# A change to a kernel

A Trainium2 kernel in Tile for eight cores. Each change is traced through the code before it is run; then its result is given, and at the end why.

## The inputs

From the reference program:

~~~python
D_MODEL = 2048
BATCH = 1
SEQ = 256
DEPTH = 2
HEAD_DIM = 128
BRANCH_HEADS = 4
BRANCH_WIDTH = BRANCH_HEADS * HEAD_DIM
N_BRANCH = 4
A_KV_HEADS = 2
A_HALF_WINDOW = 128
B_WIN_ROWS = 8
B_WIN_COLS = 16
C_PATTERNS = ((128, 1), (512, 4), (2048, 16))
C_GROUPS = len(C_PATTERNS)
C_KV_HEADS = BRANCH_HEADS
D_KV_HEADS = 2
GRID_W = 64
ROPE_THETA = 10000.0
Q_BLOCK = 128
NORM_EPS = 1e-6
F32 = jnp.float32
IN_SPLITS = (
    BRANCH_WIDTH, A_KV_HEADS * HEAD_DIM, A_KV_HEADS * HEAD_DIM, BRANCH_WIDTH,
    BRANCH_WIDTH, BRANCH_WIDTH, BRANCH_WIDTH, BRANCH_WIDTH,
    C_GROUPS * BRANCH_WIDTH, C_KV_HEADS * HEAD_DIM, C_KV_HEADS * HEAD_DIM, BRANCH_WIDTH,
    BRANCH_WIDTH, D_KV_HEADS * HEAD_DIM, D_KV_HEADS * HEAD_DIM, BRANCH_WIDTH,
    N_BRANCH * D_MODEL,
)
IN_WIDTH = sum(IN_SPLITS)
IN_OFFSETS = tuple(int(o) for o in np.cumsum(IN_SPLITS)[:-1])
kernel_name = 'hybrid_gated_four_mixer_encoder'
_drawn_inputs = setup_float32
def setup_float32(seed: int = 0) -> dict:
    key = jax.random.key(0)
    ks = jax.random.split(key, 11)
    nrm = jax.random.normal
    return {
        'x': nrm(ks[0], (BATCH, SEQ, D_MODEL), F32),
        'norm_g': 1.0 + 0.02 * nrm(ks[1], (DEPTH, D_MODEL), F32),
        'w_in': nrm(ks[2], (DEPTH, D_MODEL, IN_WIDTH), F32) * D_MODEL ** -0.5,
        'gate_b': 0.1 * nrm(ks[3], (DEPTH, N_BRANCH, D_MODEL), F32),
        'a_sink': 0.5 * nrm(ks[4], (DEPTH, BRANCH_HEADS), F32),
        'b_rpb': 0.1 * nrm(ks[5], (DEPTH, BRANCH_HEADS, 2 * B_WIN_ROWS - 1, 2 * B_WIN_COLS - 1), F32),
        'd_q_norm': 1.0 + 0.02 * nrm(ks[6], (DEPTH, HEAD_DIM), F32),
        'd_k_norm': 1.0 + 0.02 * nrm(ks[7], (DEPTH, HEAD_DIM), F32),
        'w_branch': nrm(ks[8], (DEPTH, N_BRANCH, BRANCH_WIDTH, D_MODEL), F32) * BRANCH_WIDTH ** -0.5,
        'w_out': nrm(ks[9], (DEPTH, D_MODEL, D_MODEL), F32) * D_MODEL ** -0.5,
        'final_norm_g': 1.0 + 0.02 * nrm(ks[10], (D_MODEL,), F32),
    }
def setup_float32(seed=0):
    import zlib
    import numpy as np
    out = dict(_drawn_inputs(seed))
    spreads = {}
    factors = {'norm_g': 8.0,
     'gate_b': 8.0,
     'a_sink': 8.0,
     'b_rpb': 6.749,
     'd_q_norm': 8.0,
     'd_k_norm': 8.0,
     'final_norm_g': 2.865}
    for name, (base, spread) in spreads.items():
        noise = np.random.default_rng([zlib.crc32(name.encode()), seed]).standard_normal(out[name].shape)
        drawn = base * np.exp(spread * noise) if base else spread * noise
        out[name] = __import__('jax').numpy.asarray(drawn.astype(out[name].dtype))
    for name, factor in factors.items():
        out[name] = (out[name] * factor).astype(out[name].dtype)
    return out
def setup_inputs():
    return {k: jnp.asarray(v).astype(jnp.bfloat16) for k, v in setup_float32(0).items()}
~~~

## The kernel

This version passes the check below. Parts that the changes do not touch are left out, as marked.

~~~python
import ml_dtypes
import numpy as np
import concourse.bass as bass
import concourse.tile as tile
from concourse import mybir
BF = mybir.dt.bfloat16
F16 = mybir.dt.float16
F32 = mybir.dt.float32
AF = mybir.ActivationFunctionType
ALU = mybir.AluOpType
AX = mybir.AxisListType
GROUP = [list(range(8))]
ALL = ("core_a", "core_b", "hbm")
SCALE = 128.0 ** -0.5
NEG = -1.0e30
ZMIN = -41.5
EPS = 1e-6
def input_shard_spec():
    return {
        "gate_b": (None, None, ALL),
        "w_branch": (None, None, None, ALL),
        "w_out": (None, None, ALL),
        "final_norm_g": (ALL,),
    }
# ... lines 25 to 52 left out
    col = t % 64
# ... lines 54 to 80 left out
def kernel(tc, ins, outs):
    nc = tc.nc
    x, w_in = ins["x"], ins["w_in"]
    V, S, P, T, Q = nc.vector, nc.scalar, nc.gpsimd, nc.tensor, nc.sync
# ... lines 85 to 88 left out
    mask_d = nc.inline_tensor(mask_np, name="kmask")
    pid = Q.snap(Q.partition_id())
# ... lines 91 to 95 left out
    own = Q.snap(pid * 256)
    ctb = Q.snap(t128 + 3584)
    def pick(c_off, t2_off):
        return Q.snap(c_off * not2 + t2_off * is2)
    import contextlib
    with contextlib.ExitStack() as st:
        cst = st.enter_context(tc.sbuf_pool(name="cst", bufs=1))
        wpl = st.enter_context(tc.sbuf_pool(name="wpl", bufs=1))
# ... lines 104 to 106 left out
        def pj(shape=(128, 256), dt=F32, name="pj"):
            t = psp.tile([128, 512], dt, name=name, tag="pj")
            return t[:, 0:256] if len(shape) == 2 else t[:].rearrange("p (a f) -> p a f", a=2)
        def pa(shape=(128, 512), dt=F32, name="pa"):
            return psa.tile(list(shape), dt, name=name, tag="pa")
        idb = cst.tile([128, 128], BF, name="idb")
        S.dma_start(out=idb[:], in_=eye_d[:, :])
        vg = cst.tile([16, 128], BF, name="vg")
        Q.dma_start(out=vg[:], in_=ins["norm_g"][0].rearrange("(k p) -> k p", p=128))
        ones = cst.tile([128, 128], F32, name="ones")
        onesb = cst.tile([128, 128], BF, name="onesb")
        V.memset(onesb[:], 1.0)
        V.memset(ones[:], 1.0)
        vr = cst.tile([40, 128], BF, name="vr")
        xs = cst.tile([128, 2, 2048], BF, name="xs", tag="big8")
        xv = x[0].rearrange("(b p) d -> p b d", p=128)
        W = {}
        loads = []
        gate_on = [None]
        def pace(d):
            for other in ([loads[-2]] if len(loads) >= 2 else []) + ([gate_on[0]] if gate_on[0] is not None else []):
                tc.add_manual_dep(d.ins, other.ins.name,
                                  mybir.DependencyInfo(mybir.DependencyClass.Sync, mybir.DependencyReason.DATA),
                                  reason="pace")
            loads.append(d)
        def fetch(w, c, src, h, paced):
            d = Q.dma_start(out=w[:, h, :, c], in_=src.rearrange("(r e p) c -> e p r c", e=2, p=128)[h])
            if paced:
                pace(d)
        def load_unit(l, key, off, paced=True):
            w = wpl.tile([128, 2, 8, 128], BF, name=f"w{key}{l}", tag="wu", bufs=6)
            for e in range(2):
                fetch(w, slice(0, 128), w_in[l, :, bass.ds(off, 128)], e, paced)
            W[l, key] = w
        def load_pair(l, key, off, paced=True):
            w = wpl.tile([128, 2, 8, 256], BF, name=f"w{key}{l}", tag="wp", bufs=6)
            for e in range(2):
                fetch(w, slice(0, 256), w_in[l, :, bass.ds(off, 256)], e, paced)
            W[l, key] = w
        def load_two(l, key, off0, off1, paced=True):
            w = wpl.tile([128, 2, 8, 256], BF, name=f"w{key}{l}", tag="wp", bufs=6)
            for i, o in enumerate((off0, off1)):
                for e in range(2):
                    fetch(w, slice(i * 128, (i + 1) * 128), w_in[l, :, bass.ds(o, 128)], e, paced)
            W[l, key] = w
        offs = {}
        offs["q0"] = pick(ctb, dd + p128 * 2)
        offs["k0"] = pick(ctb + 1536, dd + p128 + 512)
        offs["q1"] = pick(ctb + 512, dd + p128 * 2 + 128)
        offs["q2"] = pick(ctb + 1024, t128 + 1536)
        offs["k1"] = pick(t128 + 3072, t128 + 2048)
        offs["v0"] = pick(ctb + 2048, dd + p128 + 768)
        offs["v1"] = pick(Q.snap(((pid % 4) // 2) * 6656) + p128 * 2 + 1152, t128 + 2560)
        offs["z"] = pick(ctb + 2560, dd + p128 * 2 + 1024)
        for n in range(4):
            offs["g", n] = Q.snap(own + (8192 + n * 2048))
        def load_w_rest(l):
            wb = wpl.tile([128, 16, 256], BF, name=f"wb{l}", tag="wp", bufs=6)
            wbv = ins["w_branch"][l].rearrange("n (m p) d -> p (n m) d", p=128)
            for e in range(2):
                pace(Q.dma_start(out=wb[:, e * 8:e * 8 + 8], in_=wbv[:, e * 8:e * 8 + 8]))
            W[l, "wb"] = wb
            wo = wpl.tile([128, 2, 8, 256], BF, name=f"wo{l}", tag="wp", bufs=6)
            for e in range(2):
                fetch(wo, slice(0, 256), ins["w_out"][l], e, True)
            W[l, "wo"] = wo
        def load_x(c):
            Q.dma_start(out=xs[:, :, c * 512:(c + 1) * 512], in_=xv[:, :, c * 512:(c + 1) * 512])
        W[0, "q0"] = wpl.tile([128, 2, 8, 128], BF, name="wq00", tag="wu", bufs=6)
        for h in range(2):
            for c in ((0, 1, 2), (3,))[h]:
                load_x(c)
            fetch(W[0, "q0"], slice(0, 128), w_in[0, :, bass.ds(offs["q0"], 128)], h, False)
        for key in ("k0", "q1"):
            load_unit(0, key, offs[key], False)
        S.dma_start(out=vr[0:16, :], in_=ins["gate_b"][:, :, :].rearrange("l n (b p) -> (l n b) p", p=128))
        S.dma_start(out=vr[18:20, :], in_=ins["d_q_norm"][:, :])
        S.dma_start(out=vr[20:22, :], in_=ins["d_k_norm"][:, :])
        Q.dma_start(out=vr[16:18, :], in_=ins["norm_g"][1, bass.ds(own, 256)].rearrange("(k p) -> k p", p=128))
        load_unit(0, "k1", offs["k1"], False)
        tab = cst.tile([128, 1544], F32, name="tab")
        Q.dma_start(out=tab[:], in_=tab_d[bass.ds(pid, 1)].rearrange("o p w -> (o p) w"))
        vc = cst.tile([128, 40], F32, name="vc")
        hh = [cst.tile([128, 8, 256], F16, name=f"hh{i}", tag=f"hh{i}") for i in range(2)]
        hl = [cst.tile([128, 8, 256], F16, name=f"hl{i}", tag=f"hl{i}") for i in range(2)]
        ssq = cst.tile([128, 2], F32, name="ssq")
        g0c = cst.tile([128, 16], F32, name="g0c")
        warm = pj(name="warm")
        xts = {}
        def x_transpose(c):
            xts[c] = [pa([128, 4, 256], BF, name="xta"), psp.tile([128, 4, 256], BF, name="xtb", tag="pj")]
            for kk in (0, 2, 1, 3):
                for xt in xts[c]:
                    for b in range(2):
                        T.transpose(xt[:, kk, b * 128:(b + 1) * 128], xs[:, b, (c * 4 + kk) * 128:(c * 4 + kk + 1) * 128], idb[:])
        def x_split(ks):
            for k in ks:
                xa, xb = xts[k // 4]
                S.activation(hh[k // 8][:, k % 8], xa[:, k % 4], AF.Copy, scale=g0c[:, k:k + 1])
                V.scalar_tensor_tensor(hl[k // 8][:, k % 8], xb[:, k % 4], g0c[:, k:k + 1], hh[k // 8][:, k % 8], ALU.mult, ALU.subtract)
        def x_squares():
            for b in range(2):
                jk = wk.tile([128, 2048], BF, name="jk", tag="ev20", bufs=1)
                S.activation(jk[:], xs[:, b], AF.Square, accum_out=ssq[:, b:b + 1])
        ones16 = cst.tile([128, 128], F16, name="ones16")
        idf = tab[:, 1280:1408]
        perm = [tab[:, 0:128], tab[:, 128:256]]
        idh = cst.tile([128, 128], F16, name="idh")
        idr = cst.tile([128, 128], BF, name="idr")
        perm16 = cst.tile([128, 2, 128], F16, name="perm16")
        id5 = cst.tile([128, 128], F32, name="id5")
        col = lambda c: tab[:, 1408 + c:1409 + c]
        gbh = cst.tile([128, 16], F32, name="gbh")
        g1s = cst.tile([128, 2], F32, name="g1s")
        nc32 = cst.tile([128, 1], F32, name="nc32")
        g2s = cst.tile([128, 2], F32, name="g2s")
        sink, m2, gqs, tq = [], [], [], {}
        for key in ("q2",):
            load_unit(0, key, offs[key], False)
        load_two(0, "v", offs["v0"], offs["v1"], False)
        msk = cst.tile([128, 3, 2, 256], BF, name="msk")
        Q.dma_start(out=msk[:], in_=mask_d[bass.ds(pid, 1)].rearrange("o p s b k -> (o p) s b k"))
        rpb = ins["b_rpb"]
        bias = []
        for l in range(2):
            br = cst.tile([128, 2, 4, 64], BF, name=f"br{l}")
            for r in range(4):
                src = bass.AP(rpb.tensor if hasattr(rpb, "tensor") else rpb,
                              Q.snap((pid % 4) * 465 + (l * 1860 + (7 - r) * 31 + 15 - 63)),
                              [[1, 64], [31, 4], [1, 64]])
                Q.dma_start(out=br[(r % 2) * 64:(r % 2) * 64 + 64, r // 2], in_=src)
            bias.append(br)
        skr = cst.tile([128, 2, 2], BF, name="skr")
        Q.dma_start(out=skr[:], in_=bass.AP(ins["a_sink"].tensor if hasattr(ins["a_sink"], "tensor") else ins["a_sink"],
                                            Q.snap((pid % 2) * 2), [[0, 128], [4, 2], [1, 2]]))
        xo = cst.tile([128, 2, 256], BF, name="xo")
        Q.dma_start(out=xo[:], in_=xv[:, :, bass.ds(own, 256)])
        gfb = cst.tile([128, 256], BF, name="gfb")
        Q.dma_start(out=gfb[:], in_=ins["final_norm_g"][:].rearrange("(o d) -> o d", o=1).broadcast_to([128, 256]))
        load_unit(0, "z", offs["z"])
        for n in range(4):
            load_pair(0, f"g{n}", offs["g", n])
        load_w_rest(0)
        for key in ("q0", "k0", "q1", "k1"):
            load_unit(1, key, offs[key])
        def rope_tables(l):
            gq, gp = gqs[l]
            eng = P if l else V
            tabs = cst.tile([128, 4, 256], F32, name=f"rt{l}", tag="rt")
            for a in range(2):
                eng.tensor_scalar(tabs[:, 2 * a], tab[:, 256:512], gq[:, a:a + 1], None, ALU.mult)
                eng.tensor_scalar(tabs[:, 2 * a + 1], tab[:, 512:768], gp[:, a:a + 1], None, ALU.mult)
            return tabs
        def setup():
            vT = pa([128, 40], BF, name="vT")
            T.transpose(vT[:, 16:38], vr[0:22, :], idb[0:22, 0:22])
            V.tensor_copy(out=vc[:, 16:38], in_=vT[:, 16:38])
            V.memset(ones16[:], 256.0)
            V.tensor_copy(out=idh[:], in_=idf)
            V.tensor_copy(out=idr[:], in_=tab[:, 1416:1544])
            V.tensor_copy(out=perm16[:], in_=tab[:, 0:256].rearrange("p (a q) -> p a q", a=2))
            P.tensor_scalar(id5[:], idf, 1.0 / 32, None, ALU.mult)
            P.tensor_scalar(gbh[:], vc[:, 16:32], -1.0, None, ALU.mult)
            P.tensor_scalar(g1s[:], vc[:, 32:34], 1.0 / 16, None, ALU.mult)
            for l in range(2):
                sk = cst.tile([128, 3, 2], F32, name=f"sk{l}")
                V.memset(sk[:], NEG)
                for s in range(2):
                    for b in range(2):
                        V.tensor_scalar(sk[:, s, b:b + 1], skr[:, l, s:s + 1], col(5), col(6), ALU.mult, ALU.add)
                nsk = cst.tile([128, 3, 2], F32, name=f"nsk{l}")
                V.tensor_scalar(nsk[:], sk[:], -1.0, None, ALU.mult)
                sink.append((sk, nsk))
                mb = cst.tile([128, 2, 256], BF, name=f"mb{l}")
                P.tensor_scalar(mb[:], bias[l][:].rearrange("p b j k -> p b (j k)"), col(7), None, ALU.mult)
                P.tensor_tensor(out=mb[:], in0=mb[:], in1=msk[:, 2], op=ALU.add)
                m2.append(mb)
                gq = cst.tile([128, 2], F32, name=f"gq{l}")
                for a, r in enumerate((34 + l, 36 + l)):
                    V.tensor_scalar(gq[:, a:a + 1], vc[:, r:r + 1], col(3), col(4), ALU.mult, ALU.add)
                gp_ps = pa([128, 2], name="gp")
                T.matmul(gp_ps[:], lhsT=perm[0], rhs=gq[:], start=True, stop=True)
                gp = cst.tile([128, 2], F32, name=f"gpp{l}")
                V.tensor_copy(out=gp[:], in_=gp_ps[:])
                gqs.append((gq, gp))
            V.tensor_scalar(nc32[:], col(7), 1.0 / 32, None, ALU.mult)
            V.tensor_scalar(g2s[:], vc[:, 32:34], 2.0, None, ALU.mult)
            tq[0] = rope_tables(0)
        xoT = cst.tile([128, 2, 256], BF, name="xoT")
        xog = cst.tile([128, 2, 256], F32, name="xog", tag="jx")
        def residual():
            xo_ps = pa([128, 2, 256], BF, name="xops")
            for eb in range(2):
                for b in range(2):
                    T.transpose(xo_ps[:, eb, b * 128:(b + 1) * 128], xo[:, b, eb * 128:(eb + 1) * 128], idb[:])
            V.tensor_copy(out=xoT[:], in_=xo_ps[:])
            for eb in range(2):
                P.tensor_scalar(xog[:, eb], xoT[:, eb], g1s[:, eb:eb + 1], None, ALU.mult)
        def make_rstd(ss, scale, l):
            ms = wk.tile([128, 2], F32, name=f"ms{l}", tag="ms_", bufs=1)
            V.tensor_scalar(ms[:], ss, 1.0 / (2048 * scale), EPS / scale, ALU.mult, ALU.add)
            dg = wk.tile([128, 2, 128], F32, name=f"dg{l}", tag="dg_", bufs=1)
# ... lines 309 to 312 left out
            R = wk.tile([128, 256], F32, name=f"R{l}", tag="R_", bufs=1)
            S.activation(R[:], rp[:], AF.Ln)
            S.activation(R[:], R[:], AF.Exp, scale=-0.5)
            Ri = wk.tile([128, 256], F32, name=f"Ri{l}", tag="R2_", bufs=1)
            V.tensor_scalar(Ri[:], rp[:], col(1), None, ALU.mult)
            rc = wk.tile([128, 2], F32, name=f"rc{l}", tag="rc_", bufs=1)
# ... lines 319 to 321 left out
        def gather(cc, i, ev, send, pat):
            inc = cc.remote_dma_broadcast_einops(ev, send, remote_sem=cc.sems[i], repeat=pat)
            return lambda: cc.wait_inc(cc.sems[i], inc, acquire=[ev])
        def layer(l, hT, hL, hB, rstd, xres, exchange, before=None):
            lo = hL is not None
            QD = F32 if l == 0 else F16
            UD = F32 if l == 0 else F16
            SD = F16 if l == 0 else BF
            one_ = ones16 if l == 0 else onesb
            order = [*range(0, 16, 2), *range(1, 16, 2)] if l == 0 else list(range(16))
            def part(ps, w, h, src, c0=0, lo=False):
                for k in order[8 * h:8 * h + 8]:
                    T.matmul(ps, lhsT=w[:, k % 2, k // 2, c0:c0 + 128], rhs=src(k), start=(k == order[0] and src is hT),
                             stop=(k == order[-1] and (src is hL or not lo)))
            def unit(ps, w, c0, lo=False):
                for h in range(2):
                    for src in ((hT, hL) if lo else (hT,)):
                        part(ps, w, h, src, c0, lo)
            def new():
                return pj([128, 256], name="u")
            def rope_a(ps, key, kind):
                U = wk.tile([128, 256], UD, name=f"U{key}", tag="U", bufs=3)
                S.activation(U[:], ps[:], AF.Copy)
                sq = None
                if kind < 2:
                    sq = wk.tile([128, 256], SD, name=f"sq{key}", tag="sq", bufs=2)
                    S.activation(sq[:], ps[:], AF.Square, scale=1.0 / 16 if l == 0 else 1.0)
                return U, sq
            def rope_b(us, key, kind, scale, other=None):
# ... lines 351 to 357 left out
                if kind < 2:
                    ct, sn = tq[l][:, 2 * kind], tq[l][:, 2 * kind + 1]
                    rf = wk.tile([128, 256], F32, name=f"rf{key}", tag="rf", bufs=2)
# ... lines 361 to 366 left out
                t1 = wk.tile([128, 256], F32, name=f"t1{key}", tag="t1", bufs=2)
                t2 = wk.tile([128, 256], F32, name=f"t2{key}", tag="t2", bufs=2)
# ... lines 369 to 371 left out
                o = wk.tile([128, 256], QD, name=f"r{key}{l}", tag=f"r{key}", bufs=1)
# ... lines 373 to 378 left out
            nm = wk.tile([128, 3, 2], F32, name=f"nm{l}", bufs=1)
            ls = wk.tile([128, 3, 2], F32, name=f"ls{l}", bufs=1)
            Pm = wk.tile([128, 3, 2, 256], F16, name=f"P{l}", tag="P", bufs=1)
            def scores(j, q, k):
                sp = pa([128, 2, 256], name="sp")
                mk = msk[:, j] if j < 2 else m2[l][:]
                for b in range(2):
                    T.matmul(sp[:, b], lhsT=(idb if j < 2 else idr)[:], rhs=mk[:, b], start=True, stop=False)
                    T.matmul(sp[:, b], lhsT=q[:, b * 128:(b + 1) * 128], rhs=k[:], start=False, stop=True)
                V.tensor_reduce(nm[:, j], sp[:], AX.X, ALU.max, negate=True)
                V.tensor_tensor(out=nm[:, j], in0=nm[:, j], in1=sink[l][1][:, j], op=ALU.min)
                for b in range(2):
                    S.activation(Pm[:, j, b], sp[:, b], AF.Exp, bias=nm[:, j, b:b + 1], accum_out=ls[:, j, b:b + 1])
            zr = wk.tile([128, 3, 256], F32, name=f"zr{l}", tag="zr", bufs=1)
            tz = wk.tile([128, 3, 256], F32, name=f"tz{l}", tag="tz", bufs=1)
            def sigm(sl):
                S.activation(tz[:, sl], zr[:, sl], AF.Exp, scale=-1.0)
                S.activation(tz[:, sl], tz[:, sl], AF.Ln, bias=1.0)
                S.activation(tz[:, sl], tz[:, sl], AF.Exp, scale=-1.0)
            vv = wk.tile([128, 2, 2, 128], F16, name=f"vv{l}", tag="vv", bufs=1)
            fv = wk.tile([128, 2, 128], F16, name=f"fv{l}", tag="fv", bufs=1)
            def vproj(b):
                rc = rstd()[0]
                ps = new()
                for k in order:
                    T.matmul(ps[:], lhsT=hB(k, b), rhs=W[l, "v"][:, k % 2, k // 2], start=(k == order[0]), stop=(k == order[-1]))
                S.activation(vv[:, b], ps[:].rearrange("p (s d) -> p s d", s=2), AF.Copy, scale=rc[:, b:b + 1])
                V.tensor_scalar(zr[:, 1, b * 128:(b + 1) * 128], ps[:, 128:256], rc[:, b:b + 1], ZMIN, ALU.mult, ALU.max)
                P.tensor_scalar(fv[:, b], vv[:, b, 0], col(2), None, ALU.mult)
            tg = {}
            def gate_mm(n, b=None, ps=None, dbs=(0, 1)):
                ps = pj([128, 2, 256], name="g") if ps is None else ps
                for db in dbs:
                    for k in order:
                        lw = W[l, f"g{n}"][:, k % 2, k // 2, db * 128:(db + 1) * 128]
                        out = ps[:, db] if b is None else ps[:, db, 0:128]
                        T.matmul(out, lhsT=lw, rhs=hT(k) if b is None else hB(k, b), start=(k == order[0]), stop=(k == order[-1]))
                return ps
            def gate_1(n, ps, b=None):
                w_, o_ = (256, 0) if b is None else (128, b * 128)
                gr = wk.tile([128, 2, 256], F32, name="gr", tag="gr", bufs=2)[:, :, 0:w_]
                V.tensor_tensor(out=gr, in0=ps[:, :, 0:w_], in1=rstd()[1][:, o_:o_ + w_].rearrange("p (o f) -> p o f", o=1).broadcast_to([128, 2, w_]), op=ALU.mult)
                for db in range(2):
                    c = l * 8 + n * 2 + db
                    S.activation(gr[:, db], gr[:, db], AF.Exp, scale=-1.0, bias=gbh[:, c:c + 1])
                return gr
            def gate_2(n, gr, b=None):
                V.tensor_scalar(gr, gr, 2.0 ** 60, None, ALU.min)
                S.activation(gr, gr, AF.Ln, bias=1.0)
                w_ = 256 if b is None else 128
                t_ = wk.tile([128, 2, w_], F32, name=f"tg{n}{b}", tag=f"tg{n}{b or 0}", bufs=1)
                S.activation(t_[:], gr, AF.Exp, scale=-1.0)
                tg[n, b] = t_
            PE_ = {mybir.EngineType.PE}
            with tc.manual_schedule(engines=PE_):
                if l == 0:
# ... lines 435 to 442 left out
                    x_split((0, 2, 4, 6, 1, 3, 8, 10))
                    def mms(ps, key, ks):
                        for k in ks:
                            for src in (hT, hL):
                                T.matmul(ps[:], lhsT=W[l, key][:, k % 2, k // 2], rhs=src(k), start=(k == 0 and src is hT), stop=(k == 15 and src is hL))
                    mms(pq0, "q0", (0, 2, 4))
                    x_transpose(3)
                    x_split((12, 14, 5, 7, 9, 11, 13, 15))
                    mms(pq0, "q0", (6, 8, 10, 12, 14, 1, 3, 5, 7, 9, 11, 13, 15))
                    x_squares()
                    pk0 = new()
                    mms(pk0, "k0", order)
                    pq1, pk1 = new(), new()
                    uq0 = rope_a(pq0, "q0", 0)
                    uk0 = rope_a(pk0, "k0", 1)
                    unit(pq1[:], W[l, "q1"], 0, lo)
                    unit(pk1[:], W[l, "k1"], 0, lo)
                    setup()
                else:
                    pq0, pk0, pq1, pk1 = new(), new(), new(), new()
                    four = [(pq0, "q0"), (pk0, "k0"), (pq1, "q1"), (pk1, "k1")]
                    for b in range(2):
                        for ps, key in four:
                            if b == 0 and key == "k0":
                                before()
                            for k in order:
                                T.matmul(ps[:, b * 128:(b + 1) * 128], lhsT=W[l, key][:, k % 2, k // 2], rhs=hB(k, b), start=(k == 0), stop=(k == 15))
                    uq0 = rope_a(pq0, "q0", 0)
                    uk0 = rope_a(pk0, "k0", 1)
                rq0 = rope_b(uq0, "q0", 0, SCALE)
                rk0 = rope_b(uk0, "k0", 1, 1.0)
                uq1 = rope_a(pq1, "q1", 0)
                rq1 = rope_b(uq1, "q1", 0, SCALE)
                uk1 = rope_a(pk1, "k1", 2)
                R = rstd()[1]
# ... lines 478 to 481 left out
                szx = wk.tile([128, 256], F32, name=f"szx{l}", tag="szx", bufs=1)
                P.tensor_tensor(out=szx[:], in0=zr[:, 2], in1=tz[:, 2], op=ALU.mult)
                P.tensor_scalar(szx[:], szx[:], col(2), None, ALU.mult)
                ck = wk.tile([128, 256], F32, name="ck", tag="ck", bufs=1)
# ... lines 486 to 499 left out
                szt = wk.tile([128, 2, 128], F16, name=f"szt{l}", tag="szt", bufs=1)
                P.tensor_tensor(out=szt[:].rearrange("p b d -> p (b d)"), in0=zr[:, 1], in1=tz[:, 1], op=ALU.mult)
                g0 = gate_mm(0)
                nM = wk.tile([128, 3, 2], F32, name=f"nM{l}", bufs=1)
                c1 = wk.tile([128, 2], F32, name=f"c1{l}", bufs=1)
                V.tensor_tensor(out=c1[:], in0=nm[:, 0], in1=nm[:, 1], op=ALU.min)
                V.tensor_tensor(out=c1[:], in0=c1[:], in1=nm[:, 2], op=ALU.min)
                e1 = wk.tile([128, 3, 2], F32, name=f"e1{l}", bufs=1)
                es = wk.tile([128, 3, 2], F32, name=f"es{l}", bufs=1)
# ... lines 509 to 512 left out
                tt = wk.tile([128, 3, 2], F32, name=f"tt{l}", bufs=1)
                V.tensor_tensor(out=tt[:], in0=e1[:], in1=ls[:], op=ALU.mult)
                ts = wk.tile([128, 2], F32, name=f"ts{l}", bufs=1)
                V.tensor_tensor(out=ts[:], in0=tt[:, 0], in1=tt[:, 1], op=ALU.add)
                V.tensor_tensor(out=ts[:], in0=ts[:], in1=tt[:, 2], op=ALU.add)
                LL = wk.tile([128, 3, 2], F32, name=f"LL{l}", bufs=1)
# ... lines 519 to 526 left out
                sz0 = wk.tile([128, 256], F32, name=f"sz0{l}", tag="sq", bufs=2)
# ... lines 528 to 534 left out
                szc = wk.tile([128, 256], F32, name=f"szc{l}", tag="szc", bufs=1)
                S.activation(szc[:], szT[:], AF.Copy, scale=col(2))
                pts = []
                for j in range(3):
                    D = wk.tile([128, 2, 128], F16, name=f"D{j}", tag=f"D{j}", bufs=1)
# ... lines 540 to 545 left out
                    s_ = wk.tile([128, 2, 256], F16, name=f"pts{j}", tag=f"pts{j}", bufs=1)
# ... lines 547 to 552 left out
                send1 = wk.tile([128, 3, 256], F16, name=f"send1{l}", tag="send1", bufs=1)
# ... lines 554 to 566 left out
            yzb = wk.tile([128, 4, 2, 256], F16, name=f"yzb{l}", tag="yzb", bufs=1)
            wb = W[l, "wb"]
            send2 = [wk.tile([128, 2, 128], F16, name=f"send2{b}{l}", tag=f"send2{b}", bufs=1) for b in range(2)]
            def yz(n, m, b):
                bs = slice(b * 128, (b + 1) * 128)
                if n == 2:
                    return ev1[:, m, 0, bs]
                if n == 1:
                    return yzb[:, m, 1, bs]
                r_ = (0 if n == 0 else 2) + m // 2
                return yzb[:, r_, 0, bs] if m % 2 else ev1[:, 4 + r_, 0, bs]
            def branch_mm(b):
                out = {}
                for n in (2, 0, 1, 3):
                    ps = (pa([128, 2, 256], name="br") if n in (2, 0) else pj([128, 2, 256], name="br"))[:, :, 0:128]
                    for db in range(2):
                        for m in range(4):
                            T.matmul(ps[:, db], lhsT=wb[:, n * 4 + m, db * 128:(db + 1) * 128], rhs=yz(n, m, b), start=(m == 0), stop=(m == 3))
                    out[n] = ps
                return out
            def branch_mul(b, n, ps):
                gate = tg[3, b][:] if n == 3 else tg[n, None][:, :, b * 128:(b + 1) * 128]
                g_ = wk.tile([128, 2, 128], F32, name="gm", tag="gm", bufs=3)
                V.tensor_tensor(out=g_[:], in0=ps, in1=gate, op=ALU.mult)
                return g_
            def add(a, c, dst=None):
                dst = dst or wk.tile([128, 2, 128], F32, name="ga", tag="ga", bufs=2)
                V.tensor_tensor(out=dst[:], in0=a[:], in1=c[:], op=ALU.add)
                return dst
            def branch(b, g3):
                gr3 = gate_1(3, g3, b)
                ps = branch_mm(b)
                a = branch_mul(b, 2, ps[2])
                c = branch_mul(b, 0, ps[0])
                gate_2(3, gr3, b)
                a = add(a, c)
                a = add(a, branch_mul(b, 1, ps[1]))
                add(a, branch_mul(b, 3, ps[3]), send2[b])
            with tc.manual_schedule(engines={mybir.EngineType.PE, mybir.EngineType.DVE}):
                gr1 = gate_1(1, g1)
                gate_2(1, gr1)
                g2 = gate_mm(2)
                g3 = gate_mm(3, 0)
                gr2 = gate_1(2, g2)
                gate_2(2, gr2)
                for b, e in ((0, V), (1, P)):
                    bs = slice(b * 128, (b + 1) * 128)
                    e.tensor_tensor(out=yzb[:, :, :, bs], in0=ev1[:, 4:8, 1:3, bs], in1=ev1[:, 0:4, 1:3, bs], op=ALU.mult)
                branch(0, g3)
                wait_a = gather(cc, 1, ev2[0][:], send2[0][:], "R p a f -> S p R a f")
                branch(1, gate_mm(3, 1))
                wait_b = gather(cc, 2, ev2[1][:], send2[1][:], "R p a f -> S p R a f")
                wait_a()
                wait_b()
            wo = W[l, "wo"]
            if l == 0:
                x1 = cst.tile([128, 2, 256], F32, name="x1")
                s3 = cst.tile([128, 2, 130], F32, name="s3")
                sp = pa([128, 2], name="ssp")
                for b in range(2):
                    bs = slice(b * 128, (b + 1) * 128)
                    ps = new()
                    for eb in range(2):
                        es_ = slice(eb * 128, (eb + 1) * 128)
                        for r in range(8):
                            for db in range(2):
                                T.matmul(ps[:, es_], lhsT=wo[:, db, r, es_], rhs=ev2[b][:, r, db], start=(r == 0 and db == 0), stop=(r == 7 and db == 1))
                    def message():
                        for eb in range(2):
                            es_ = slice(eb * 128, (eb + 1) * 128)
                            d_ = V.scalar_tensor_tensor(s3[:, b, eb * 64:(eb + 1) * 64].bitcast(F16), ps[:, es_], g2s[:, eb:eb + 1], xog[:, eb, bs], ALU.mult, ALU.add)
                        return d_
                    if b == 0:
                        message()
                        gather(cc, 3, evx[:, 0, :, 0:128], s3[:, 0, 0:128], "R p f -> S p R f")()
                    sqx = wk.tile([128, 2, 128], F32, name=f"sqx{b}", tag="sq", bufs=2)
                    V.scalar_tensor_tensor(x1[:, :, bs], ps[:].rearrange("p (a q) -> p a q", a=2), 32.0, xres[:, :, bs], ALU.mult, ALU.add)
                    S.activation(sqx[:], x1[:, :, bs], AF.Square)
                    if b == 1:
                        s3_end = message()
                    def squares(b=b, sqx=sqx):
                        for eb in range(2):
                            T.matmul(sp[:, b:b + 1], lhsT=sqx[:, eb], rhs=ones[:, 0:1], start=(eb == 0), stop=(eb == 1))
                    if b == 0:
                        squares()
                gate_on[0] = s3_end
                load_unit(1, "q2", offs["q2"])
                load_two(1, "v", offs["v0"], offs["v1"])
                def after():
                    squares()
                    V.tensor_copy(out=s3[:, 1, 128:130], in_=sp[:])
                    gather(cc, 4, evx[:, 1], s3[:, 1], "R p f -> S p R f")()
                return x1, evx, after
            s4 = [cst.tile([128, 129], F32, name=f"s4{b}") for b in range(2)]
            waits = []
            for b in range(2):
                ps = new()
                for k in range(16):
                    T.matmul(ps[:], lhsT=ev2[b][:, k // 2, k % 2], rhs=wo[:, k % 2, k // 2], start=(k == 0), stop=(k == 15), skip_group_check=True)
                    if k == 0:
                        for eb in range(2):
                            T.matmul(ps[:, eb * 128:(eb + 1) * 128], lhsT=xres[:, eb, b * 128:(b + 1) * 128], rhs=id5[:], start=False, stop=False, skip_group_check=True)
                jq = wk.tile([128, 256], F32, name="jq", tag="gm", bufs=3)
                s4s = wk.tile([128, 1], F32, name="s4s", tag="s4s", bufs=2)
                S.activation(jq[:], ps[:], AF.Square, scale=32.0, accum_out=s4s[:])
                V.scalar_tensor_tensor(s4[b][:].bitcast(F16)[:, 0:256], ps[:], 2.0, gfb[:], ALU.mult, ALU.mult)
                V.tensor_copy(out=s4[b][:, 128:129], in_=s4s[:])
                waits.append(gather(cc, 3 + b, evx[b][:], s4[b][:], "R p f -> S p R f"))
            for w_ in waits:
                w_()
            return evx
        r0 = []
        def rstd0():
            if not r0:
                r0.append(make_rstd(ssq[:], 1.0, 0))
            return r0[0]
        def bufs12(l):
            return (wk.tile([128, 8, 3, 256], F16, name=f"ev1{l}", tag="ev1", bufs=1),
                    [wk.tile([128, 8, 2, 128], F16, name=f"ev2{b}{l}", tag=f"ev2{b}", bufs=1) for b in range(2)])
        def exchange(l, stack):
            ev1, ev2 = bufs12(l)
            if l == 0:
                evx = cst.tile([128, 2, 8, 130], F32, name="ev3", tag="big8")
                last = [evx[:]]
            else:
                evx = [cst.tile([128, 8, 129], F32, name=f"ev4{b}", tag=f"hl{b}") for b in range(2)]
                last = [e[:] for e in evx]
            cc = stack.enter_context(tc.collective(replica_groups=GROUP, shared_outs=[ev1[:], ev2[0][:], ev2[1][:], *last], sems=5))
            return cc, ev1, ev2, evx
        cs0, cs1 = contextlib.ExitStack(), contextlib.ExitStack()
        x1, ev3, after = layer(0, lambda k: hh[k // 8][:, k % 8], lambda k: hl[k // 8][:, k % 8],
                               lambda k, b: hh[k // 8][:, k % 8, b * 128:(b + 1) * 128], rstd0, xoT, lambda: exchange(0, cs0))
        def before1():
            after()
            cs0.close()
        tq[1] = rope_tables(1)
        load_unit(1, "z", offs["z"])
        for n in range(4):
            load_pair(1, f"g{n}", offs["g", n])
        load_w_rest(1)
        ev3h = ev3[:].bitcast(F16)
        r1 = []
        def rstd1():
            if not r1:
                ss1 = cst.tile([128, 2], F32, name="ss1")
                V.tensor_reduce(ss1[:], ev3[:, 1, :, 128:130].rearrange("p r b -> p b r"), AX.X, ALU.add)
                r1.append(make_rstd(ss1[:], 256.0, 1))
            return r1[0]
        ev4 = layer(1, lambda k: ev3h[:, :, k // 2, (k % 2) * 128:(k % 2) * 128 + 128], None,
                    lambda k, b: ev3h[:, b, k // 2, (k % 2) * 128:(k % 2) * 128 + 128], rstd1, x1, lambda: exchange(1, cs1), before1)
        cs1.close()
        ob = cst.tile([128, 2, 2048], BF, name="ob", tag="big8")
        epsf = cst.tile([128, 1], F32, name="epsf")
        V.memset(epsf[:], EPS / 256)
        ov = outs[0][0].rearrange("(b p) d -> p b d", p=128)
        for b in range(2):
            ev4h = ev4[b][:].bitcast(F16)
            ss2 = wk.tile([128, 1], F32, name="ss2", tag="ss2", bufs=2)
            rcf = wk.tile([128, 1], F32, name="rcf", tag="rcf", bufs=2)
# ... lines 726 to 734 left out
~~~

## The check

Each version is built for the chip and then run in the instruction-level simulator with its race detector on. The run must end, and the outputs must be finite and agree with the reference within bounds. A version can fail by a data race, a semaphore race, a deadlock, NaN or inf, wrong values, a read of memory that it has not written, or a refusal by the build. The simulator fills memory that was never written with NaN and refuses most reads of bytes that still belong to an earlier tile. Tile gives a tile its slot at its first write; tiles of one tag take their slots in the order in which the code first writes them, while other ready work may be reordered; a deadlock over slots is found when the kernel is built. The race detector takes semaphore waits and drains, with what follows from them, as order. Queue order serves between TensorE's matmuls and transposes, except in the row-tile case below; on another engine it does not order a compute instruction's write after an earlier compute instruction's read, whatever the distance. It also counts as data races, when nothing orders them, two engines on one PSUM bank and 32-partition quadrant, reads included; two matmuls from different row tiles of one tiling mode into one bank and quadrant; and two Pool instructions in which different Q7 cores both read or both write the same 16 partitions, the cores being counted from each operand's start partition. A wait on an engine's compute instruction covers its earlier compute instructions. Most reads of SBUF or PSUM bytes last written under another tensor's name are refused, padding included.

## Change 1, to the kernel above

~~~diff
--- before.py
+++ after.py
@@ -123,6 +123,7 @@
         W = {}
         loads = []
         gate_on = [None]
+        between = [lambda: None]
         def pace(d):
             for other in ([loads[-2]] if len(loads) >= 2 else []) + ([gate_on[0]] if gate_on[0] is not None else []):
                 tc.add_manual_dep(d.ins, other.ins.name,
@@ -133,6 +134,7 @@
             d = Q.dma_start(out=w[:, h, :, c], in_=src.rearrange("(r e p) c -> e p r c", e=2, p=128)[h])
             if paced:
                 pace(d)
+            between[0]()
         def load_unit(l, key, off, paced=True):
             w = wpl.tile([128, 2, 8, 128], BF, name=f"w{key}{l}", tag="wu", bufs=6)
             for e in range(2):
@@ -160,15 +162,17 @@
         offs["z"] = pick(ctb + 2560, dd + p128 * 2 + 1024)
         for n in range(4):
             offs["g", n] = Q.snap(own + (8192 + n * 2048))
-        def load_w_rest(l):
+        def load_w_rest(l, paced=True):
             wb = wpl.tile([128, 16, 256], BF, name=f"wb{l}", tag="wp", bufs=6)
             wbv = ins["w_branch"][l].rearrange("n (m p) d -> p (n m) d", p=128)
             for e in range(2):
-                pace(Q.dma_start(out=wb[:, e * 8:e * 8 + 8], in_=wbv[:, e * 8:e * 8 + 8]))
+                d = Q.dma_start(out=wb[:, e * 8:e * 8 + 8], in_=wbv[:, e * 8:e * 8 + 8])
+                if paced:
+                    pace(d)
             W[l, "wb"] = wb
             wo = wpl.tile([128, 2, 8, 256], BF, name=f"wo{l}", tag="wp", bufs=6)
             for e in range(2):
-                fetch(wo, slice(0, 256), ins["w_out"][l], e, True)
+                fetch(wo, slice(0, 256), ins["w_out"][l], e, paced)
             W[l, "wo"] = wo
         def load_x(c):
             Q.dma_start(out=xs[:, :, c * 512:(c + 1) * 512], in_=xv[:, :, c * 512:(c + 1) * 512])
@@ -221,34 +225,33 @@
         nc32 = cst.tile([128, 1], F32, name="nc32")
         g2s = cst.tile([128, 2], F32, name="g2s")
         sink, m2, gqs, tq = [], [], [], {}
-        for key in ("q2",):
-            load_unit(0, key, offs[key], False)
+        msk = cst.tile([128, 3, 2, 256], BF, name="msk")
+        rpb = ins["b_rpb"]
+        bias = [cst.tile([128, 2, 4, 64], BF, name=f"br{l}") for l in range(2)]
+        skr = cst.tile([128, 2, 2], BF, name="skr")
+        xo = cst.tile([128, 2, 256], BF, name="xo")
+        gfb = cst.tile([128, 256], BF, name="gfb")
+        def load_bias(l, r):
+            src = bass.AP(rpb.tensor if hasattr(rpb, "tensor") else rpb,
+                          Q.snap((pid % 4) * 465 + (l * 1860 + (7 - r) * 31 + 15 - 63)),
+                          [[1, 64], [31, 4], [1, 64]])
+            Q.dma_start(out=bias[l][(r % 2) * 64:(r % 2) * 64 + 64, r // 2], in_=src)
+        def load_sink():
+            Q.dma_start(out=skr[:], in_=bass.AP(ins["a_sink"].tensor if hasattr(ins["a_sink"], "tensor") else ins["a_sink"],
+                                                Q.snap((pid % 2) * 2), [[0, 128], [4, 2], [1, 2]]))
+        small = [load_sink, *[lambda r=r: load_bias(0, r) for r in range(4)],
+                 lambda: Q.dma_start(out=msk[:], in_=mask_d[bass.ds(pid, 1)].rearrange("o p s b k -> (o p) s b k")),
+                 lambda: Q.dma_start(out=xo[:], in_=xv[:, :, bass.ds(own, 256)]),
+                 *[lambda r=r: load_bias(1, r) for r in range(4)],
+                 lambda: Q.dma_start(out=gfb[:], in_=ins["final_norm_g"][:].rearrange("(o d) -> o d", o=1).broadcast_to([128, 256]))]
+        between[0] = lambda: small.pop(0)() if small else None
+        load_unit(0, "q2", offs["q2"], False)
         load_two(0, "v", offs["v0"], offs["v1"], False)
-        msk = cst.tile([128, 3, 2, 256], BF, name="msk")
-        Q.dma_start(out=msk[:], in_=mask_d[bass.ds(pid, 1)].rearrange("o p s b k -> (o p) s b k"))
-        rpb = ins["b_rpb"]
-        bias = []
-        for l in range(2):
-            br = cst.tile([128, 2, 4, 64], BF, name=f"br{l}")
-            for r in range(4):
-                src = bass.AP(rpb.tensor if hasattr(rpb, "tensor") else rpb,
-                              Q.snap((pid % 4) * 465 + (l * 1860 + (7 - r) * 31 + 15 - 63)),
-                              [[1, 64], [31, 4], [1, 64]])
-                Q.dma_start(out=br[(r % 2) * 64:(r % 2) * 64 + 64, r // 2], in_=src)
-            bias.append(br)
-        skr = cst.tile([128, 2, 2], BF, name="skr")
-        Q.dma_start(out=skr[:], in_=bass.AP(ins["a_sink"].tensor if hasattr(ins["a_sink"], "tensor") else ins["a_sink"],
-                                            Q.snap((pid % 2) * 2), [[0, 128], [4, 2], [1, 2]]))
-        xo = cst.tile([128, 2, 256], BF, name="xo")
-        Q.dma_start(out=xo[:], in_=xv[:, :, bass.ds(own, 256)])
-        gfb = cst.tile([128, 256], BF, name="gfb")
-        Q.dma_start(out=gfb[:], in_=ins["final_norm_g"][:].rearrange("(o d) -> o d", o=1).broadcast_to([128, 256]))
-        load_unit(0, "z", offs["z"])
+        load_unit(0, "z", offs["z"], False)
         for n in range(4):
-            load_pair(0, f"g{n}", offs["g", n])
-        load_w_rest(0)
-        for key in ("q0", "k0", "q1", "k1"):
-            load_unit(1, key, offs[key])
+            load_pair(0, f"g{n}", offs["g", n], False)
+        load_w_rest(0, False)
+        load_unit(1, "q0", offs["q0"], False)
         def rope_tables(l):
             gq, gp = gqs[l]
             eng = P if l else V
@@ -257,11 +260,17 @@
                 eng.tensor_scalar(tabs[:, 2 * a], tab[:, 256:512], gq[:, a:a + 1], None, ALU.mult)
                 eng.tensor_scalar(tabs[:, 2 * a + 1], tab[:, 512:768], gp[:, a:a + 1], None, ALU.mult)
             return tabs
-        def setup():
+        def setup_vectors():
             vT = pa([128, 40], BF, name="vT")
             T.transpose(vT[:, 16:38], vr[0:22, :], idb[0:22, 0:22])
             V.tensor_copy(out=vc[:, 16:38], in_=vT[:, 16:38])
             V.memset(ones16[:], 256.0)
+            for l in range(2):
+                gq = cst.tile([128, 2], F32, name=f"gq{l}")
+                for a, r in enumerate((34 + l, 36 + l)):
+                    V.tensor_scalar(gq[:, a:a + 1], vc[:, r:r + 1], col(3), col(4), ALU.mult, ALU.add)
+                gqs.append(gq)
+        def setup():
             V.tensor_copy(out=idh[:], in_=idf)
             V.tensor_copy(out=idr[:], in_=tab[:, 1416:1544])
             V.tensor_copy(out=perm16[:], in_=tab[:, 0:256].rearrange("p (a q) -> p a q", a=2))
@@ -281,14 +290,12 @@
                 P.tensor_scalar(mb[:], bias[l][:].rearrange("p b j k -> p b (j k)"), col(7), None, ALU.mult)
                 P.tensor_tensor(out=mb[:], in0=mb[:], in1=msk[:, 2], op=ALU.add)
                 m2.append(mb)
-                gq = cst.tile([128, 2], F32, name=f"gq{l}")
-                for a, r in enumerate((34 + l, 36 + l)):
-                    V.tensor_scalar(gq[:, a:a + 1], vc[:, r:r + 1], col(3), col(4), ALU.mult, ALU.add)
+                gq = gqs[l]
                 gp_ps = pa([128, 2], name="gp")
                 T.matmul(gp_ps[:], lhsT=perm[0], rhs=gq[:], start=True, stop=True)
                 gp = cst.tile([128, 2], F32, name=f"gpp{l}")
                 V.tensor_copy(out=gp[:], in_=gp_ps[:])
-                gqs.append((gq, gp))
+                gqs[l] = (gq, gp)
             V.tensor_scalar(nc32[:], col(7), 1.0 / 32, None, ALU.mult)
             V.tensor_scalar(g2s[:], vc[:, 32:34], 2.0, None, ALU.mult)
             tq[0] = rope_tables(0)
@@ -406,13 +413,15 @@
                 V.tensor_scalar(zr[:, 1, b * 128:(b + 1) * 128], ps[:, 128:256], rc[:, b:b + 1], ZMIN, ALU.mult, ALU.max)
                 P.tensor_scalar(fv[:, b], vv[:, b, 0], col(2), None, ALU.mult)
             tg = {}
+            marks = {}
             def gate_mm(n, b=None, ps=None, dbs=(0, 1)):
                 ps = pj([128, 2, 256], name="g") if ps is None else ps
                 for db in dbs:
                     for k in order:
                         lw = W[l, f"g{n}"][:, k % 2, k // 2, db * 128:(db + 1) * 128]
                         out = ps[:, db] if b is None else ps[:, db, 0:128]
-                        T.matmul(out, lhsT=lw, rhs=hT(k) if b is None else hB(k, b), start=(k == order[0]), stop=(k == order[-1]))
+                        d_ = T.matmul(out, lhsT=lw, rhs=hT(k) if b is None else hB(k, b), start=(k == order[0]), stop=(k == order[-1]))
+                        marks.setdefault((n, b, db), d_)
                 return ps
             def gate_1(n, ps, b=None):
                 w_, o_ = (256, 0) if b is None else (128, b * 128)
@@ -456,6 +465,7 @@
                     uq0 = rope_a(pq0, "q0", 0)
                     uk0 = rope_a(pk0, "k0", 1)
                     unit(pq1[:], W[l, "q1"], 0, lo)
+                    setup_vectors()
                     unit(pk1[:], W[l, "k1"], 0, lo)
                     setup()
                 else:
@@ -581,7 +591,8 @@
                     ps = (pa([128, 2, 256], name="br") if n in (2, 0) else pj([128, 2, 256], name="br"))[:, :, 0:128]
                     for db in range(2):
                         for m in range(4):
-                            T.matmul(ps[:, db], lhsT=wb[:, n * 4 + m, db * 128:(db + 1) * 128], rhs=yz(n, m, b), start=(m == 0), stop=(m == 3))
+                            d_ = T.matmul(ps[:, db], lhsT=wb[:, n * 4 + m, db * 128:(db + 1) * 128], rhs=yz(n, m, b), start=(m == 0), stop=(m == 3))
+                            marks.setdefault(("br", b, n), d_)
                     out[n] = ps
                 return out
             def branch_mul(b, n, ps):
@@ -609,12 +620,20 @@
                 g3 = gate_mm(3, 0)
                 gr2 = gate_1(2, g2)
                 gate_2(2, gr2)
+                if l == 0:
+                    gate_on[0] = marks[2, None, 1]
+                    for key in ("k0", "q1"):
+                        load_unit(1, key, offs[key])
                 for b, e in ((0, V), (1, P)):
                     bs = slice(b * 128, (b + 1) * 128)
                     e.tensor_tensor(out=yzb[:, :, :, bs], in0=ev1[:, 4:8, 1:3, bs], in1=ev1[:, 0:4, 1:3, bs], op=ALU.mult)
                 branch(0, g3)
                 wait_a = gather(cc, 1, ev2[0][:], send2[0][:], "R p a f -> S p R a f")
                 branch(1, gate_mm(3, 1))
+                if l == 0:
+                    W[1, "k1"] = wpl.tile([128, 2, 8, 128], BF, name="wk11", tag="wu", bufs=6)
+                    gate_on[0] = marks["br", 1, 0]
+                    fetch(W[1, "k1"], slice(0, 128), w_in[1, :, bass.ds(offs["k1"], 128)], 0, True)
                 wait_b = gather(cc, 2, ev2[1][:], send2[1][:], "R p a f -> S p R a f")
                 wait_a()
                 wait_b()
@@ -637,24 +656,28 @@
                             d_ = V.scalar_tensor_tensor(s3[:, b, eb * 64:(eb + 1) * 64].bitcast(F16), ps[:, es_], g2s[:, eb:eb + 1], xog[:, eb, bs], ALU.mult, ALU.add)
                         return d_
                     if b == 0:
-                        message()
+                        gate_on[0] = message()
+                        fetch(W[1, "k1"], slice(0, 128), w_in[1, :, bass.ds(offs["k1"], 128)], 1, True)
                         gather(cc, 3, evx[:, 0, :, 0:128], s3[:, 0, 0:128], "R p f -> S p R f")()
                     sqx = wk.tile([128, 2, 128], F32, name=f"sqx{b}", tag="sq", bufs=2)
                     V.scalar_tensor_tensor(x1[:, :, bs], ps[:].rearrange("p (a q) -> p a q", a=2), 32.0, xres[:, :, bs], ALU.mult, ALU.add)
                     S.activation(sqx[:], x1[:, :, bs], AF.Square)
                     if b == 1:
-                        s3_end = message()
+                        message()
                     def squares(b=b, sqx=sqx):
                         for eb in range(2):
                             T.matmul(sp[:, b:b + 1], lhsT=sqx[:, eb], rhs=ones[:, 0:1], start=(eb == 0), stop=(eb == 1))
                     if b == 0:
                         squares()
-                gate_on[0] = s3_end
-                load_unit(1, "q2", offs["q2"])
-                load_two(1, "v", offs["v0"], offs["v1"])
                 def after():
                     squares()
-                    V.tensor_copy(out=s3[:, 1, 128:130], in_=sp[:])
+                    gate_on[0] = V.tensor_copy(out=s3[:, 1, 128:130], in_=sp[:])
+                    load_unit(1, "q2", offs["q2"])
+                    load_two(1, "v", offs["v0"], offs["v1"])
+                    load_unit(1, "z", offs["z"])
+                    for n in range(4):
+                        load_pair(1, f"g{n}", offs["g", n])
+                    load_w_rest(1)
                     gather(cc, 4, evx[:, 1], s3[:, 1], "R p f -> S p R f")()
                 return x1, evx, after
             s4 = [cst.tile([128, 129], F32, name=f"s4{b}") for b in range(2)]
@@ -700,10 +723,6 @@
             after()
             cs0.close()
         tq[1] = rope_tables(1)
-        load_unit(1, "z", offs["z"])
-        for n in range(4):
-            load_pair(1, f"g{n}", offs["g", n])
-        load_w_rest(1)
         ev3h = ev3[:].bitcast(F16)
         r1 = []
         def rstd1():
~~~

### Trace

1. The hunks, in order.
   - `between = [lambda: None]`, and `fetch` now calls `between[0]()` after its DMA.
   - `load_w_rest(l, paced=True)`: pacing of wb and wo becomes optional (tag wp).
   - The msk, br, skr, xo and gfb loads go into a list `small`, drained one per fetch. Layer 0's z, g and w_rest loads, and layer 1's q0, become unpaced. Layer 1's k0, q1 and k1 loads leave this place.
   - `setup` splits off `setup_vectors` (vT, vc, ones16, gq); `gqs` is filled in two stages.
   - `marks` records matmuls in `gate_mm`. A call to `setup_vectors()` goes between units q1 and k1. `branch_mm` also records marks.
   - Layer 0's second block loads k0 and q1 of layer 1, then half 0 of k1. Half 1 follows `message()` for b=0.
   - `after` takes all remaining layer 1 loads, gated on the `tensor_copy` into s3; the old calls outside are removed.

2. Is every small load issued before its reader? The list holds 1 (sink) + 4 (bias 0) + 1 (msk) + 1 (xo) + 4 (bias 1) + 1 (gfb) = 12 entries. Fetches after `between[0]` is set: q2 gives 2, `load_two` v gives 4 (total 6), z gives 2 (8), g0 gives 2 (10), g1 gives 2 (12). The first pops `load_sink`, the sixth msk, the twelfth gfb. From g2 on, `if small else None` returns None. All twelve are emitted before `layer(0, ...)`, hence before `setup` reads skr, bias and msk, before `residual` reads xo, and before gfb is read in layer 1. `lambda r=r` binds each r, so the four row blocks differ: `(r % 2) * 64` and `r // 2` take (0,0), (64,0), (0,1), (64,1), covering all of br. Earlier fetches (q0, k0, q1, k1 of layer 0) meet the no-op. Closed.

3. Can Q stall before the small loads on a slot that needs `setup`? Tag wu has six slots: q0, k0, q1, k1, q2, z of layer 0 fill them fresh. Tag wp has six: v, g0, g1, g2, g3, wb fill them fresh. None of these waits. The first that must wait is wo0, which needs a release, the earliest being v of layer 0, and it comes after the twelfth small load. The next, layer 1's q0, needs the release of layer 0's q0, whose matmuls depend on no later Q load. No cycle.

4. Are the later slots consistent? Order in wu: layer 1's q0, k0, q1, k1, q2, z, taking the places of layer 0's in the same order. Layer 0's k0, q1, k1 are read in the first block, before the second block emits the new loads; q2 and z of layer 0 are read in layer 0, before `after`. In wp: wo0 can take v0's slot, v1 g0's, layer 1's g0 g1's, g1 g2's, g2 g3's, g3 wb0's, wb1 wo0's. All those readers precede `after` in PE order, since the wo0 matmuls of both halves are in `layer(0)`. The last, wo1, needs v1's release: alive at that point are v1, g0 to g3 and wb1, six tiles. Its load is emitted before `vproj` of layer 1 in code.

5. Does that wo1 wait close a cycle through `after`? In `after`, `load_w_rest(1)` precedes `gather(cc, 4, ...)`, and layer 1's b=1 matmuls need that gather, and vproj needs it too. If the send were on Q with its order pinned behind wo1, a deadlock would follow. The send's engine is not visible. In the old text, `load_w_rest(1)` stood after `layer(0)` returned and before `layer(1)`, while `after` ran inside `before1`, so wo1's load already preceded gather 4 in code. The relation between these two is therefore unchanged. Nor do the newly moved q2, v, z, g and wb1 loads add any slot or pacing wait beyond step 4's releases, the copy and `loads[-2]`. The gather's data, `s3[:, 1]`, depends on the copy and on `message()`, neither depending on a load from `after`. No new cycle.

6. Is the copy that gates these loads reachable? `gate_on[0] = V.tensor_copy(out=s3[:, 1, 128:130], in_=sp[:])` needs `squares()` for b=1. That runs on PE after pq0's b=0 matmuls, which read layer 1's q0 weight and ev3's half 0. The q0 weight was loaded unpaced; half 0 came by gather 3. Neither needs a load of `after`. The following k0, q1 and k1 matmuls use weights loaded in layer 0. Closed.

7. Do the layer 0 gates exist when used, and can they be reached? `marks[2, None, 1]` is set in `gate_mm(2)` with b None and db 1, run four statements before. `marks["br", 1, 0]` is set in `branch_mm(1)` for n=0, inside `branch(1, ...)` just above. `setdefault` keeps the first matmul of each. The k0/q1 gate matmul needs g2 weights, loaded unpaced earlier on Q. The br matmul needs wb0 and the first exchange. The half 1 gate is `message()` for b=0, which needs wo0 and `wait_a`; wo0 is ahead on Q and waits only on vproj. `loads` starts empty now, so `loads[-2]` first applies to the third paced DMA. Every gate precedes its load in code, so each edge points backwards. `other.ins.name` needs a returned instruction from `T.matmul`; the old code takes one from a VectorE call by the same attribute, and these are half-width matmuls. The printed lines show nothing against it.

8. Is k1 of layer 1 wholly written before reading? `W[1, "k1"]` is created once. `fetch(..., 0, True)` writes `w[:, 0]` and the later one writes `w[:, 1]`. Unit k1 reads `[:, k % 2, k // 2]`, both halves, in layer 1, after both writes in code, so the dependencies cover it. A completed DMA is known only by its full semaphore count, as the Trainium skill says in DMA: Bandwidth & Descriptors; the waits for tile data are generated. Closed.

9. Does `setup_vectors` break an operand? The vT transpose reads `vr[0:22]`: rows 0:16, 16:18, 18:20 and 20:22 are each loaded earlier. The copy fills `vc[:, 16:38]`; the gq ops read columns 34 to 37, within it. `col(3)` and `col(4)` lie in tab, loaded whole. VectorE reads the PSUM tile, which the Trainium skill's PSUM page permits for bf16. Then `setup` takes `gq = gqs[l]`, uses it as the matmul's rhs, and sets `gqs[l] = (gq, gp)` before `rope_tables(0)` unpacks index 0. `rope_tables(1)` comes after layer 0, with index 1 replaced too. gbh, g1s and g2s still read vc later.

10. Does moving the vT transpose before unit k1 disturb PSUM? Tag pa still meets xta tiles, vT, gp, gp in the same sequence. vT's slot release is the VectorE copy, which does not read pk1; pk1 is a pj tile. The earlier xta tiles are read by `x_split`, emitted before. A separate bank per live tile keeps the copy off the bank of the k1 matmuls. Closed.

11. Can the lost pacing expose a race? The `loads[-2]` edges that are gone only ordered loads into disjoint tiles. With the paced edges gone, reuse of slots still rests on tile releases and readers still wait on the writes. No remaining line relies on a pace edge for data: the removed `s3_end` only gated loads. No added tiles increase SBUF; br becomes two tiles of the same names in a list.

12. Weighing: no fault is established. The riskiest access is wo1's load from `after`, ahead of gather 4 and waiting on v1's slot; the unchanged code order of `load_w_rest(1)` before `after`'s gather closes it. Unseen sides are the send engine and the builder's treatment of these edges to matmuls. The forecast is a pass.

Verdict before the run: it passes the check (chance of passing: 86 in 100).

### Result

The version passed the check.

## Why change 1 passed

A near version deadlocked:

~~~text
concourse.bass_interp.DeadlockException: Deadlock detected!
Tile wv1_1335 (needed by I-1336, InstDMACopy from kernel.py::134) is waiting for a slot of tag 'wp' of pool 'wpl' (bufs=6); all of that tag's slots are held by wb1_1294, wg01_1282, wg11_1285, wg21_1288, wg31_1291, wo1_1297.
If the tiles on a line above must be live at the same time, raise bufs= for their tag or give some of them another tag.
Core 0, ins I-1337, InstDMACopy from kernel.py::134 deadlocked waiting for instruction I-1336, InstDMACopy from kernel.py::134 to start in instruction I-1337
[cut]
~~~

From that version to this one:

~~~diff
--- before.py
+++ after.py
@@ -675,4 +675,8 @@
                     load_unit(1, "q2", offs["q2"])
                     load_two(1, "v", offs["v0"], offs["v1"])
+                    load_unit(1, "z", offs["z"])
+                    for n in range(4):
+                        load_pair(1, f"g{n}", offs["g", n])
+                    load_w_rest(1)
                     gather(cc, 4, evx[:, 1], s3[:, 1], "R p f -> S p R f")()
                 return x1, evx, after
@@ -720,8 +724,4 @@
             cs0.close()
         tq[1] = rope_tables(1)
-        load_unit(1, "z", offs["z"])
-        for n in range(4):
-            load_pair(1, f"g{n}", offs["g", n])
-        load_w_rest(1)
         ev3h = ev3[:].bitcast(F16)
         r1 = []
~~~

Tag `wp` has six slots, and its tiles are first written in code order. The weak place is where layer 1's `v` stands in that order.

Here `after` emits `load_two(1, "v", ...)`, then `g0` to `g3`, then `load_w_rest(1)`. With `v0, g0, g1, g2, g3, wb0` in the six slots, `wo0` replaces `v0`, `v1` replaces `g0`, the layer 1 gates replace `g1, g2, g3, wb0`, and `wb1` replaces `wo0`. All those old tiles are read in layer 0. Only `wo1` waits on a layer 1 reader, the one of `v1`.

The near version kept the gate and `load_w_rest(1)` calls after `layer(0, ...)` returned, while `v` was loaded in `after`, which runs from `before1` inside layer 1. So the gates, `wb1` and `wo1` came first and filled all six slots: exactly the holders in the message. `v1` then needed a layer 1 tile released. Their first printed reader, `gate_mm(0)`, stands after `szt` reads `zr[:, 1]`, which `vproj` writes from `W[l, "v"]`; PE follows code order. The call that reads `g1` is among the lines left out, but the message shows its tile still held. The wait therefore closed on itself.

In the kernel before the change, `load_two(1, "v", ...)` ran at the end of `layer(0)`, ahead of those outer calls. The rule on first writes and slots comes from the check; the six holders come from the message.

The trace in hindsight. The forecast was right. Step 4 decided it: it lists `v1` before `g1`'s, `g2`'s, `g3`'s and `wb0`'s successors and finds only `wo1` waiting on `v1`. Step 5 leaves the send engine open; the pass settles that `wo1` ahead of gather 4 does not hang this build. Step 12 closes its riskiest access on unchanged code order; the near version has that order of `wo1` and gather 4 too and deadlocks, so for tag `wp` what bears the weight is `v1` coming first in `after`. Step 7's doubt about edges to matmuls is settled too: the build took them. A chip run is not run.

To carry over. When prefetches of one tag move between a function body and a callback that runs later, list the tag's first writes in executed code order, and check that no tile needs a slot whose holder is read only after that tile's own reader.
